# A change to a kernel

A Trainium2 kernel in raw Bass. Each change is traced through the code before it is run; then its result is given, and at the end why.

## The inputs

From the reference program:

~~~python
D_MODEL = 1024
BATCH = 1
SEQ = 512
DEPTH = 2
DEC_BATCH = 1
DEC_SEQ = 512
PAST_LEN = 128
N_META = 16
N_MIXERS = 2
N_ATTN_LAYERS = (DEPTH + 1) // 2
N_SSD_LAYERS = DEPTH // 2
EPS = 1e-6
MLA_HEADS = 16
QK_NOPE_DIM = 64
QK_ROPE_DIM = 32
QK_HEAD_DIM = QK_NOPE_DIM + QK_ROPE_DIM
V_HEAD_DIM = 64
Q_LORA_RANK = 384
KV_LORA_RANK = 256
ROPE_BASE = 10000.0
Q_BLOCK = 128
D_INNER = 2 * D_MODEL
SSD_HEAD_DIM = 64
SSD_HEADS = D_INNER // SSD_HEAD_DIM
SSD_GROUPS = 4
HEADS_PER_GROUP = SSD_HEADS // SSD_GROUPS
D_STATE = 128
D_CONV = 5
CONV_DIM = D_INNER + 2 * SSD_GROUPS * D_STATE
CHUNK = 128
META_PAD = CHUNK - N_META
FFN_HIDDEN = -(-8 * D_MODEL // (3 * 256)) * 256
kernel_name = 'hybrid_mla_ssd_encoder'
~~~

The reference program's inputs, by name, type and shape:

~~~text
x_prompt: float32 [1, 512, 1024]
x_sample: float32 [1, 512, 1024]
meta_tokens: float32 [16, 1024]
mix_norm: float32 [2, 1024]
ffn_norm: float32 [2, 1024]
mla_w_in: float32 [1, 1024, 672]
mla_q_norm: float32 [1, 384]
mla_kv_norm: float32 [1, 256]
mla_w_q_up: float32 [1, 384, 1536]
mla_w_kv_up: float32 [1, 256, 2048]
mla_q_head_norm: float32 [1, 96]
mla_k_head_norm: float32 [1, 96]
mla_w_out: float32 [1, 1024, 1024]
ssd_w_in: float32 [1, 1024, 5184]
ssd_conv_w: float32 [1, 5, 3072]
ssd_conv_b: float32 [1, 3072]
ssd_dt_bias: float32 [1, 2, 32]
ssd_a_log: float32 [1, 2, 32]
ssd_d: float32 [1, 32]
ssd_norm: float32 [1, 2048]
ssd_w_out: float32 [1, 2048, 1024]
ffn_w_gate: float32 [2, 1024, 2816]
ffn_w_up: float32 [2, 1024, 2816]
ffn_w_down: float32 [2, 2816, 1024]
final_norm: float32 [1024]
~~~

## The kernel

This version passes the check below. Parts that the changes do not touch are left out, as marked.

~~~python
import math
from contextlib import ExitStack, contextmanager
import numpy as np
import concourse.bass as bass
from concourse import mybir
F32 = mybir.dt.float32
F32R = mybir.dt.float32r
I32 = mybir.dt.int32
ALU = mybir.AluOpType
ACT = mybir.ActivationFunctionType
AX_X = mybir.AxisListType.X
AX_XY = mybir.AxisListType.XY
# ... lines 13 to 15 left out
SEQ = 512
NSEQ = 2
L = N_META + SEQ
T = NSEQ * L
# ... lines 20 to 22 left out
NB = 3
NT = T // NB
CB = NC // NB
KD = D_MODEL // P
EPS = 1e-6
HEADS, NOPE, ROPE, VD = 16, 64, 32, 64
QK = NOPE + ROPE
PAIRS = HEADS // 2
Q_RANK, KV_RANK = 384, 256
KQ, KKV = Q_RANK // P, KV_RANK // P
D_INNER, GROUPS, D_STATE, D_CONV, SHEADS, SP_ = 2048, 4, 128, 5, 32, 64
# ... lines 34 to 40 left out
F_STEPS = F_TILES // F_STEP
BLK = 8
CK = 128
CPS = SEQ // CK
# ... lines 45 to 47 left out
GC = HPG * SP_
SCAN = GROUPS * WIN
JOBS = 7
READS = 7
# ... lines 52 to 57 stand in the diff
TURN_BANKS = (4, 6, 7, 4)
LAST_TURN_BANKS = (0, 1, 3, 4)
CW = 106
KB = 5
KW = NSEQ * KB
# ... lines 63 to 90 left out
V_OUT = V_Z + Z_TILES
V_FFN1 = V_OUT + GROUPS * NSEQ * KD // 2
LAST_STEP = (0, 3, 4, 5, 1, 2, 6, 7)
KH = KD // 2
PRODUCT_PAIRS = 2 * (F_STEPS - 1)
SLOTS = 5
PLAIN = 2 * F_STEP
HG = 2 * F_STEP
GROUPS_DOWN = -(-F_TILES // HG)
V_DOWN = V_FFN1 + 2
S_A = V_DOWN % 2
BANK_A, BANK_B, BANK_C, BANK_D = (3, 4), 6, 7, 5
# ... lines 103 to 112 stand in the diff
QUADRANT = {2: 0, 7: 3, 4: 2, 3: 1}
TAPS = {1: (0, 0), 6: (1, 1), 7: (2, 3)}
def pair_units(u0, p):
    base = u0 + PLAIN + 6 * (p // 2)
    return (base, base + 4) if p % 2 == 0 else (base + 3, base + 5)
def step_down(u0, i):
    return u0 + PLAIN + 6 * i + 1 if i < F_STEPS - 1 else u0 + PLAIN + 6 * i
# ... lines 120 to 134 left out
class Again:
    def __init__(self, sem, given):
        self.sem, self.given = sem, given
    def at(self, n):
        return self.given + n
# ... lines 140 to 148 left out
    def want(self, sem, k=1):
        self.seen[sem.name] = self.seen.get(sem.name, 0) + k
        return self._value(0, sem)
    def ahead(self, sem, k=1):
        return self._value(0, sem) + k
    def adds(self, sem, k=1):
        self.made[sem.name] = self.made.get(sem.name, 0) + k
        return k
# ... lines 157 to 166 left out
        for which, counts in enumerate((self.seen, self.made)):
# ... lines 168 to 210 left out
def encoder(nc, tensors):
# ... lines 212 to 224 left out
    Wraw = [sb(f"Wraw{s}", [P, BLK, P]) for s in range(2)]
    Whi = [sb(f"Whi{s}", [P, BLK, P], F32R) for s in range(2)]
    Wlo = [sb(f"Wlo{s}", [P, BLK, P], F32R) for s in range(2)]
    H = sb("H", [P, KD, T])
# ... lines 229 to 231 left out
    SQ = sb("SQ", [P, T])
# ... lines 233 to 235 left out
    RMS = sb("RMS", [P, T])
# ... lines 237 to 255 left out
    with ExitStack() as s:
        UF = [sb(f"UF{k}", [P, KD, T], F32, s) for k in range(2)]
    Uhi, Ulo = sb("Uhi", [P, KD, T], F32R, low), sb("Ulo", [P, KD, T], F32R, low)
# ... lines 259 to 273 left out
    with ExitStack() as s:
        GATE, SILU, HID = (sb(n, [P, T], F32, s) for n in ("GATE", "SILU", "HID"))
# ... lines 276 to 278 left out
        with ExitStack() as s2:
            T1, T2, T3 = (sb(n, [P, 2, KH, SEQ], F32R, s2) for n in ("T1", "T2", "T3"))
        with ExitStack() as s2:
            TF1, TF2, TF3 = (sb(n, [P, 2, KH, SEQ], F32, s2) for n in ("TF1", "TF2", "TF3"))
            S1, S4 = (sb(n, [P, SEQ], F32, s2) for n in ("S1", "S4"))
# ... lines 284 to 314 left out
    with ExitStack() as s:
# ... lines 316 to 321 left out
        BCH1, CCH1 = (sb(n, [P, SEQ], F32, s) for n in ("BCH1", "CCH1"))
        GD = sb("GD", [P, CPS, CK], F32, s)
        LHS1 = sb("LHS1", [P, 2, SEQ], F32R, s)
        JUNK = sb("JUNK", [P, GC], F32, s)
        G = [sb(f"G{k}", [P, CPS, CK], F32, s) for k in range(2)]
    LHS, X, BCH, CCH = [LHS0, LHS1], [X0, X1], [BCH0, BCH1], [CCH0, CCH1]
    RAW = [Wraw[s][:, k * KH:(k + 1) * KH, :].rearrange("p k m -> p (k m)")
           for s in (S_A, 1 - S_A) for k in range(2)]
    R11, R12, R21, R22 = RAW
    OPHI, OPLO = ([W[s][:, k * KH:(k + 1) * KH, :].rearrange("p k m -> p (k m)")
                   for s in (S_A, 1 - S_A) for k in range(2)] for W in (Whi, Wlo))
# ... lines 333 to 338 stand in the diff
    HL = [T2[:].rearrange("p a (f h) n -> p (a f) (h n)", h=NSEQ), Ulo[:, 0:HG, 0:NSEQ * SEQ]]
    SQRING, FIRST_RING = (SS, SQ, GATE, SILU), (SS, SQ, KR[0], SSQ[1])
    TA, TB = ([t[:, k * GC:(k + 1) * GC] for k in range(2)] for t in (SQ, SS))
    KX = RMS[:, 0:GC]
# ... lines 343 to 347 left out
    PS = base.enter_context(nc.psum_tensor("PS", [P, 8, 512], F32))
# ... lines 349 to 362 left out
        return i % NSEQ * CPS + k
    def wide(ap, n):
        return ap.unsqueeze(2).broadcast_to([P, ap.shape[1], n])
    def behind(i, k):
# ... lines 367 to 372 stand in the diff
        if k in (5, 6, 7):
            t = {5: T1, 6: T2, 7: T3}[k]
            return t[:, 0], t[:, 1]
        if k == 4:
            return turned_half(Uhi), turned_half(Ulo)
        k0, s = {1: (0, 0), 2: (KH, 0), 3: (KH, 1)}[k]
        return tuple(ap[:, k0:k0 + KH, s * L + N_META:(s + 1) * L] for ap in (Uhi, Ulo))
    def bank_of(p, k):
        return {2: BANK_B, 5: BANK_C, 3: BANK_C}.get(k, BANK_A[p % 2])
    def real_group(b):
        return PS[:, NB * b:NB * b + NSEQ, 0:SEQ]
    raw_full = [sem(f"raw_full{s}") for s in range(2)]
    w_full = [sem(f"w_full{s}") for s in range(2)]
    w_free = [sem(f"w_free{s}") for s in range(2)]
    to_vector = [sem(f"to_vector{b}") for b in range(2)]
    to_scalar = [sem(f"to_scalar{b}") for b in range(2)]
    grp_free = [sem(f"grp_free{b}") for b in range(2)]
# ... lines 390 to 395 left out
    stat_full, row_ready = sem("stat_full"), sem("row_ready")
# ... lines 397 to 400 left out
    ks_ready, qs_ready = sem("ks_ready"), sem("qs_ready")
# ... lines 402 to 404 left out
    pt_vector, pt_scalar, rinv_ready = sem("pt_vector"), sem("pt_scalar"), sem("rinv_ready")
    ov_full, o_evicted, w_high = sem("ov_full"), sem("o_evicted"), sem("w_high")
    o_split = sem("o_split")
    gate_ready, silu_ready, hid_ready = sem("gate_ready"), sem("silu_ready"), sem("hid_ready")
# ... lines 409 to 425 left out
    proj_full, proj_taken, whi_ready = sem("proj_full"), sem("proj_taken"), sem("whi_ready")
# ... lines 427 to 433 left out
    prod_done, tapped = Again(sc_full, HEADS * KW), Again(nb_ready, HEADS * KW)
    quad_taken, quad_silu = Again(p_full, HEADS * KW), Again(pt_vector, HEADS * KW)
    sum_made, high_made, low_made = (Again(x, HEADS * KW) for x in (pt_scalar, rinv_ready, ov_full))
    quarter_in, quad_out = ([Again(x, 2 * 16) for x in x_in[k:k + 4]] for k in (0, 4))
# ... lines 438 to 443 stand in the diff
    u_half, third_full = [sem(f"u_half{s}") for s in range(NSEQ)], sem("third_full")
    block = base.enter_context(nc.Block())
    @block.sync
    def _(sp):
        c = Counts()
        def load(u, s):
            sp.dma_start(Wraw[s][:], w_d[u].rearrange("p (k m) -> p k m", m=P)
                         if isinstance(u, int) else
                         w_d[bass.ds(u, 1)].rearrange("o p (k m) -> p (o k) m", m=P)).then_inc(raw_full[s], 16)
        def load_z(group, q):
            u, v = V_Z + group * TILES_PER_GROUP, V_Z + group * TILES_PER_GROUP + q
            sp.wait_ge(w_full[v % 2], c.want(w_full[v % 2]))
            for k in range(2):
                sp.dma_start(Wraw[v % 2][:, k * HALF:(k + 1) * HALF, :],
                             w_d[u:u + HALF].rearrange("m p (k n) -> p k m n", n=P)[:, 2 * q + k])\
                    .then_inc(raw_full[v % 2], 16)
        def load_out(n):
            v, u = V_OUT + n, U0_SSD_OUT + n // (NSEQ * CPS) * CPS + n % CPS // 2
            sp.wait_ge(w_full[v % 2], c.want(w_full[v % 2]))
            at = n % 2 * HALF * P
            sp.dma_start(Wraw[v % 2][:].rearrange("p (j k) m -> p j (k m)", j=2),
                         w_d[u:u + 3:2].rearrange("j p n -> p j n")[:, :, at:at + HALF * P])\
                .then_inc(raw_full[v % 2], 16)
# ... lines 467 to 492 left out
        for u in range(2, U0_PAIR):
            sp.wait_ge(w_full[u % 2], c.want(w_full[u % 2]))
            load(u, u % 2)
        def load_qk(p):
            v = unit_qk(p)
            sp.wait_ge(w_full[v % 2], c.want(w_full[v % 2]))
            load(U0_PAIR + 4 * (p // 2) + 2 * (p % 2), v % 2)
        def load_v(g):
            v = unit_v(g)
            sp.wait_ge(w_full[v % 2], c.want(w_full[v % 2]))
            for e in range(2):
                sp.dma_start(Wraw[v % 2][:, e * KKV:(e + 1) * KKV, :],
                             w_d[U0_PAIR + 4 * g + 2 * e + 1].rearrange("p (k m) -> p k m", m=P)[:, 0:KKV, :])\
                    .then_inc(raw_full[v % 2], 16)
# ... lines 507 to 534 left out
        def load_units(u0, s0, n):
            with sp.Fori(0, n // 2) as i, \
# ... lines 537 to 539 left out
                for k in range(2):
                    s = (s0 + k) % 2
                    sp.wait_ge(w_full[s], c.want(w_full[s]))
                    load(i * 2 + (u0 + k), s)
            if n % 2:
                s = (s0 + n - 1) % 2
                sp.wait_ge(w_full[s], c.want(w_full[s]))
                load(u0 + n - 1, s)
        def load_last_step(u0, s0):
            for k, at in enumerate(LAST_STEP):
                s = (s0 + k) % 2
                sp.wait_ge(w_full[s], c.want(w_full[s]))
# ... lines 552 to 590 left out
        def load_quarter(p, q):
            sp.dma_start(RAW[q], w_d[pair_units(U0_FFN1, p)[q // 2]][:, q % 2 * SEQ:(q % 2 + 1) * SEQ])\
                .then_inc(quarter_in[q].sem, 16)
        def save_plain(k):
            sp.wait_ge(plain_hid.sem, plain_hid.at(k + 1))
            sp.dma_start(hid_d[k], HID[:, 0:NSEQ * SEQ]).then_inc(plain_out.sem, 16)
        def save_quadrant(p, q):
            sp.wait_ge(quad_taken.sem, quad_taken.at(taken(p, q)))
            sp.dma_start(hid_d[F_STEP * (p // 2 + 1) + q // 2, :, q % 2 * SEQ:(q % 2 + 1) * SEQ], HQ[q])\
                .then_inc(quad_out[q].sem, 16)
        def load_down(n):
            s = (V_DOWN + n) % 2
            if n >= HG * (GROUPS_DOWN - 1):
                load(step_down(U0_FFN1, F_STEPS - 1) + n % HG, s)
# ... lines 605 to 618 stand in the diff
                sp.wait_ge(down_added.sem, down_added.at(g - 1))
            for q in range(4):
                sp.wait_ge(quad_out[q].sem, quad_out[q].at(16 * min(2 * g + 1, F_STEPS - 1)))
            for k in range(min(HG, F_TILES - HG * g)):
                sp.dma_start(HL[g % 2][:, k, :].bitcast(F32), hid_d[HG * g + k]).then_inc(hid_in[k].sem, 16)
        load_units(U0_FFN1, V_FFN1, PLAIN)
        for s in (S_A, 1 - S_A):
            sp.wait_ge(w_full[s], c.want(w_full[s]))
            for q in (0, 1) if s == S_A else (2, 3):
                load_quarter(0, q)
# ... lines 629 to 635 stand in the diff
                load_quarter(p + 1, 0)
            if p and p % 2 == 0:
                save_quadrant(p - 1, 2)
            if more:
                sp.wait_ge(low_made.sem, low_made.at(AT[p, 7] + 1))
                load_quarter(p + 1, 2)
# ... lines 642 to 645 left out
            if more:
                sp.wait_ge(low_made.sem, low_made.at(AT[p, 4] + 1))
                load_quarter(p + 1, 3)
# ... lines 649 to 658 left out
        for n in range(2, F_TILES):
            sp.wait_ge(w_full[(V_DOWN + n) % 2], c.want(w_full[(V_DOWN + n) % 2]))
# ... lines 661 to 663 left out
        for k in range(KD):
            sp.wait_ge(out_ready, k + 1)
            sp.dma_start(real_half(out_d[k], 1), real_half(H[:, k, :], 1)).then_inc(out_done, 16)
        sp.wait_ge(out_done, 16 * NSEQ * KD)
    @block.gpsimd
    def _(pool):
        c = Counts()
        def split(s, loads=1):
            pool.wait_ge(raw_full[s], c.want(raw_full[s], 16 * loads))
            pool.wait_ge(w_free[s], c.want(w_free[s]))
            pool.tensor_tensor(Whi[s][:], Wraw[s][:], ones.unsqueeze(1).broadcast_to([P, BLK, P]), ALU.mult)\
                .then_inc(pool_steps, c.adds(pool_steps))
            pool.wait_ge(pool_steps, c.given(pool_steps))
            pool.tensor_tensor(Wlo[s][:], Wraw[s][:], Whi[s][:].bitcast(F32), ALU.subtract)\
                .then_inc(w_full[s], c.adds(w_full[s]))
# ... lines 679 to 694 left out
        pool.wait_ge(raw_full[s], c.want(raw_full[s], 32))
        pool.wait_ge(w_free[s], c.want(w_free[s]))
# ... lines 697 to 700 left out
        pool.tensor_tensor(Wlo[s][:, 0:2 * KKV], Wraw[s][:, 0:2 * KKV], Whi[s][:, 0:2 * KKV].bitcast(F32),
                           ALU.subtract).then_inc(w_full[s], c.adds(w_full[s]))
# ... lines 703 to 710 left out
        def low_part(n):
            s = (V_OUT + n) % 2
            pool.wait_ge(raw_full[s], c.want(raw_full[s], 16))
            pool.wait_ge(whi_ready, n + 1)
            pool.tensor_tensor(Wlo[s][:], Wraw[s][:], Whi[s][:].bitcast(F32), ALU.subtract)\
                .then_inc(w_full[s], c.adds(w_full[s]))
# ... lines 717 to 775 left out
            if n == 3:
                low_part(0)
        for n in range(SCAN - 2, SCAN + 3):
            c.want(raw_full[(V_OUT + n) % 2], 16)
# ... lines 780 to 789 stand in the diff
                pool.wait_ge(quarter_in[q].sem, quarter_in[q].at(16 * (p + 1)))
            pool.tensor_tensor(S1[:], R21, R22, ALU.add).then_inc(sum_made.sem, 1)
# ... lines 792 to 803 stand in the diff
                pool.wait_ge(prod_done.sem, prod_done.at(len(PRODUCTS) - 3 + 3 * n))
            split((V_DOWN + n) % 2, 2 if n < HG * (GROUPS_DOWN - 1) else 1)
        pool.wait_ge(factors_in, 1)
        for k in range(DVE_TILES, KD):
            pool.wait_ge(h_scaled, k - DVE_TILES + 1)
            h = real_half(H[:, k, :], 0)
            pool.tensor_tensor(h, h, real_half(RMS[:], 0), ALU.mult).then_inc(out_pool, 1)
    @block.tensor
    def _(pe):
        c = Counts()
        now = {"slot": None, "release": None}
        def mm(out, lhsT, rhs, start=True, stop=True):
            ins = pe.matmul(out, lhsT, rhs, start=start, stop=stop, skip_group_check=True)
            if now["release"] is not None:
                ins.then_inc(w_free[now["release"]], c.adds(w_free[now["release"]]))
                now["release"] = None
            return ins
        def enter_unit(u):
            s = u % 2
            pe.wait_ge(w_full[s], c.want(w_full[s]))
            now["release"], now["slot"] = now["slot"], s
        def product(out, blocks, Xhi, Xlo, kts, ready=None, inside=None):
# ... lines 826 to 836 left out
        def real_product(out, blocks, Xhi, Xlo, kts, at, ready=None, inside=None):
# ... lines 838 to 865 left out
        def factors_inside():
            pe.wait_ge(row_ready, c.want(row_ready))
# ... lines 868 to 880 left out
        for m in range(U_MLA_IN):
            enter_unit(m)
            pe.wait_ge(grp_free[m % 2], c.want(grp_free[m % 2]))
# ... lines 884 to 904 left out
        def project(out, s, blocks, kts, i0=0, i1=None):
            steps = [(blk, kt, W, X) for blk, kt in zip(blocks, kts) for W, X in ((Whi, Chi), (Whi, Clo), (Wlo, Chi))]
            i1 = len(steps) if i1 is None else i1
            for i in range(i0, i1):
                blk, kt, W, X = steps[i]
# ... lines 910 to 913 left out
        def project_k(p, s, bank=A_PREP):
            now["slot"] = unit_qk(p) % 2
            if s == 0:
                pe.wait_ge(w_full[now["slot"]], c.want(w_full[now["slot"]]))
# ... lines 918 to 931 left out
        def project_v(g, part, bank=A_PREP):
            s = unit_v(g) % 2
            if part == 0:
                pe.wait_ge(w_full[s], c.want(w_full[s]))
# ... lines 936 to 1087 left out
        for m in range(U_OUT):
            enter_unit(U0_OUT + m)
            pe.wait_ge(grp_free[m % 2], c.want(grp_free[m % 2]))
            product(group(m % 2), range(KD), Ohi, Olo, range(KD), o_split if m == 0 else None)\
                .then_inc(to_vector[m % 2], c.adds(to_vector[m % 2]))
        def feed_forward(u0, b0, meta):
            b = [b0]
            def grp():
                b[0] ^= 1
                return b[0] ^ 1
# ... lines 1098 to 1105 left out
            def column(u, ready=None, inside=None):
                g = grp()
                enter_unit(u)
                pe.wait_ge(grp_free[g], c.want(grp_free[g]))
                times_u(g, ready, inside).then_inc(to_vector[g], c.adds(to_vector[g]))
# ... lines 1111 to 1120 left out
            def last_tile(g, blocks, hi, lo):
# ... lines 1122 to 1128 left out
                ins.then_inc(to_vector[g], c.adds(to_vector[g]))
            def factor_product(t):
                p, k = PRODUCTS[t]
                bank, (hi, lo) = bank_of(p, k), operand(k)
                pe.wait_ge(low_made.sem, low_made.at(t + 1))
                if k == 1:
                    if p == 0:
                        pe.wait_ge(grp_free[1], c.ahead(grp_free[1]))
# ... lines 1137 to 1150 left out
                if p == 0 and k in (6, 5, 7, 4):
                    pe.wait_ge(t_ready.sem, t_ready.at({6: 1, 5: 2, 7: 3, 4: 4}[k]))
# ... lines 1153 to 1157 left out
                ins.then_inc(prod_done.sem, 1)
            def down_group(n):
                for m in range(KD):
# ... lines 1161 to 1163 left out
                    pe.wait_ge(grp_free[g], c.want(grp_free[g]))
                    if n == 0 and m == 1:
                        pe.wait_ge(quad_taken.sem, quad_taken.at(4 * PRODUCT_PAIRS))
# ... lines 1167 to 1174 left out
                    ins.then_inc(to_vector[g], c.adds(to_vector[g]))
            def down(u, hi=HIDhi, lo=HIDlo):
# ... lines 1177 to 1180 left out
                for m in range(KD):
# ... lines 1182 to 1184 left out
                    pe.wait_ge(grp_free[g], c.want(grp_free[g]))
# ... lines 1186 to 1188 left out
                    times_hid(g, [m * F_STEP % BLK + k for k in range(F_STEP)], hi, lo)\
                        .then_inc(to_vector[g], c.adds(to_vector[g]))
# ... lines 1191 to 1197 left out
            def after_real_tile(kt):
# ... lines 1199 to 1201 left out
                if kt == 5:
                    pe.wait_ge(row_ready, c.want(row_ready))
# ... lines 1204 to 1211 left out
            else:
                first, second = u0 % 2, (u0 + 1) % 2
                pe.wait_ge(w_full[first], c.want(w_full[first]))
                pe.wait_ge(grp_free[0], c.want(grp_free[0]))
                now["slot"] = first
                half_column(0, 0, u_half[0])
                pe.wait_ge(w_full[second], c.want(w_full[second]))
                pe.wait_ge(grp_free[1], c.want(grp_free[1]))
                now["slot"] = second
                half_column(3, 0)
                now["slot"] = first
                half_column(1, 1, u_half[1]).then_inc(to_vector[0], c.adds(to_vector[0]))
                now["slot"] = second
                half_column(4, 1, None, first_free).then_inc(to_vector[1], c.adds(to_vector[1]))
# ... lines 1226 to 1233 stand in the diff
                for n in range(GROUPS_DOWN - 1):
                    down_group(n)
                down(V_DOWN + HG * (GROUPS_DOWN - 1), HH[1], HL[1])
                return b[0]
            per = 2 * F_STEP + 2
            with pe.Fori(0, F_STEPS - 2) as i, \
                    c.rounds(F_STEPS - 2, i,
                             {w_full[0]: 3, w_full[1]: 3, grp_free[0]: 6, grp_free[1]: 6, hid_split: F_STEP},
                             {w_free[0]: 3, w_free[1]: 3, to_vector[0]: 6, to_vector[1]: 6}):
                column(u0 + 2 * F_STEP)
                down(u0 + 2 * F_STEP + 1)
                for k in range(1, 2 * F_STEP):
                    column(u0 + 2 * F_STEP + 2 + k)
# ... lines 1247 to 1256 left out
        pe.wait_ge(grp_free[b], c.want(grp_free[b]))
        product(group(b), range(KD), Uhi, Ulo, range(KD), u_ready).then_inc(to_scalar[b], c.adds(to_scalar[b]))
# ... lines 1259 to 1281 left out
        for t in range(CONV_TILES):
            g = (other(b), b)[t % 2]
            enter_unit(U0_SSD_IN + t)
            pe.wait_ge(grp_free[g], c.want(grp_free[g]))
# ... lines 1286 to 1301 left out
            ins.then_inc(to_vector[g], c.adds(to_vector[g]))
        for g in range(2):
            pe.wait_ge(grp_free[g], c.ahead(grp_free[g]))
        pe.wait_ge(xt_taken, 2 * (Z_TILES + GROUPS))
        def cumulative_sums():
# ... lines 1307 to 1315 left out
            mm(PS[:, 6, 0:WINS * SHEADS], lower, A[:, 1].rearrange("p w h -> p (w h)")).then_inc(tab_full, 1)
# ... lines 1317 to 1527 left out
    def _(act):
# ... lines 1529 to 1711 left out
        for k in range(KD):
            act.dma_start(H[:, k, :], x_d[k]).then_inc(x_in[k], 16)
        gain_and_squares("ffn0", lambda k: act.wait_ge(h_ready, c.want(h_ready)))
        def take_factors():
            act.wait_ge(spread_full, c.want(spread_full))
            act.activation(real(RMS[:]), PS[:, 6:8, :], ACT.Copy).then_inc(spread_taken, c.adds(spread_taken))
# ... lines 1718 to 1722 left out
            act.sem_inc(rms_ready, 1)
# ... lines 1724 to 1729 left out
        def feed_forward(n):
            def silu():
                act.wait_ge(gate_ready, c.want(gate_ready))
                act.activation(SILU[:, 0:n], GATE[:, 0:n], ACT.Silu).then_inc(silu_ready, c.adds(silu_ready))
            def split(k, hi=HIDhi):
                act.wait_ge(hid_ready, c.want(hid_ready))
                act.activation(hi[:, k, 0:n], HID[:, 0:n], ACT.Copy).then_inc(hid_hi, c.adds(hid_hi))
# ... lines 1737 to 1766 left out
        act.sem_inc(grp_free[0], 1)
        act.sem_inc(dt_raw, 1)
# ... lines 1769 to 1789 left out
        for t in range(CONV_TILES + 1):
# ... lines 1791 to 1796 left out
            if t < KD:
                act.dma_start(saved_d[t], H[:, t, :]).then_inc(h_saved, 16)
# ... lines 1799 to 1825 left out
        act.activation(RWhi[:].rearrange("p (b n) -> p b n", b=2), PS[:, 6:8, :], ACT.Copy).then_inc(rows_hi, 1)
# ... lines 1827 to 1830 left out
        def raw_given(n):
            s = (V_OUT + n) % 2
            loads = sum(u % 2 == s for u in range(U0_PAIR)) + sum(u % 2 == s for u in range(U0_OUT, V_Z))
            loads += sum(unit_qk(p) % 2 == s for p in range(PAIRS)) + 2 * sum(unit_v(g) % 2 == s for g in range(PAIRS // 2))
            return 16 * (loads + Z_TILES + n // 2 + 1)
        def high_part(n):
            s = (V_OUT + n) % 2
# ... lines 1838 to 1843 stand in the diff
        def half(n, h):
            return M[n % 2][:, h * HALF:(h + 1) * HALF, :].rearrange("p h l -> p (h l)")
        def take_decays(n):
            for h in range(2):
# ... lines 1848 to 1850 left out
                act.activation(half(n, h), PS[:, 2 * h, :], ACT.Copy).then_inc(l_ready, 1)
# ... lines 1852 to 1855 left out
        def take_bc(i):
# ... lines 1857 to 1860 left out
            act.activation(G[i % 2][:].rearrange("p c l -> p (c l)"), PS[:, 5, :], ACT.Copy).then_inc(g_ready, 1)
# ... lines 1862 to 1877 left out
        def take_back(j):
            act.dma_start(HB[j % HBACK][:], real_half(saved_d[j % KD], j // KD)).then_inc(h_back[j % HBACK], 16)
# ... lines 1880 to 1912 left out
        for m in range(KD):
            if m + SOON - 1 < KD:
                high_half(0, m + SOON - 1)
            if m % 2 == 0:
                high_part(SCAN - 2 + m // 2)
# ... lines 1918 to 1922 left out
        high_part(SCAN + 2)
        last_squares()
        act.wait_ge(sq_by[0], c.want(sq_by[0]))
# ... lines 1926 to 1931 stand in the diff
            act.wait_ge(gate_ready, c.want(gate_ready))
            act.activation(SILU[:, 0:NSEQ * SEQ], GATE[:, 0:NSEQ * SEQ], ACT.Silu)\
                .then_inc(silu_ready, c.adds(silu_ready))
        def high_operand(made, at, hi, exact):
            act.wait_ge(made.sem, made.at(at))
            act.activation(hi, exact, ACT.Copy).then_inc(t_high.sem, 1)
        def high_factor(j):
            p, k = PRODUCTS[j]
            if j < 3:
                act.wait_ge(third_full, 1)
            else:
                act.wait_ge(prod_done.sem, prod_done.at(max(j - SLOTS, 0) + 1))
            if k in (1, 2, 4):
                q = {1: 0, 2: 1, 4: 3}[k]
# ... lines 1946 to 1952 stand in the diff
            act.wait_ge(prod_done.sem, prod_done.at(t + 1))
            if p % 2:
                if p == 1:
# ... lines 1956 to 1958 left out
            elif p:
                act.wait_ge(quad_taken.sem, quad_taken.at(taken(p - 1, q)))
            elif q < 2:
                act.wait_ge(silu_ready, c.given(silu_ready))
            else:
                act.wait_ge(plain_hid.sem, plain_hid.at(F_STEP))
            act.activation((SG, HQ)[p % 2][q], PS[:, BANK_A[p % 2], :], ACT.Copy).then_inc(tapped.sem, 1)
# ... lines 1966 to 1968 left out
        high_operand(t1_made, KH, T1[:, 0], TF1[:, 1])
        plain_silu()
        high_operand(t2_made, KH, T2[:, 0], TF2[:, 1])
# ... lines 1972 to 1988 stand in the diff
                high_factor(3)
                high_factor(4)
            for x in silus.get(t, ()):
                quadrant_silu(*x)
        assert max(silus) < len(PRODUCTS)
# ... lines 1994 to 1999 stand in the diff
        for k in range(KD - 1):
            act.wait_ge(h_ready, c.want(h_ready))
            if k >= 4:
# ... lines 2003 to 2005 left out
        for s in range(NSEQ):
            act.wait_ge(h_half, s + 1)
            act.activation(real_half(SQRING[1][:], s), real_half(H[:, KD - 1, :], s), ACT.Square).then_inc(sq_half, 1)
        act.wait_ge(sq_full, c.given(sq_full))
        act.wait_ge(sq_half, NSEQ)
        for k in range(DVE_TILES, KD):
            h = real_half(H[:, k, :], 0)
            act.activation(h, h, ACT.Copy, scale=col("final", k)).then_inc(h_scaled, 1)
        act.wait_ge(tail_spread, 1)
        act.activation(real_half(RMS[:], 0), PS[:, 6, :], ACT.Copy).then_inc(factors_in, 1)
        for k in (0, 1, 4, 2, 5, 3, 6, 7):
# ... lines 2017 to 2020 left out
            act.dma_start(real_half(out_d[k], 0), real_half(H[:, k, :], 0)).then_inc(out_done, 16)
        act.wait_ge(out_done, 16 * NSEQ * KD)
    @block.vector
    def _(vec):
# ... lines 2025 to 2040 left out
        def low_u(k, gain):
            vec.wait_ge(hi_ready, c.want(hi_ready))
            vec.scalar_tensor_tensor(Ulo[:, k, :], H[:, k, :], col(gain, k), Uhi[:, k, :].bitcast(F32),
                                     ALU.mult, ALU.subtract).then_inc(u_ready, c.adds(u_ready))
# ... lines 2045 to 2068 left out
        def step(ins):
            ins.then_inc(vec_steps, c.adds(vec_steps))
            vec.wait_ge(vec_steps, c.given(vec_steps))
# ... lines 2072 to 2077 left out
        for m in range(KQ + KKV):
            vec.wait_ge(hi_ready, c.want(hi_ready))
            gain = col("q_norm", m) if m < KQ else col("kv_norm", m - KQ)
            vec.scalar_tensor_tensor(Clo[:, m, :], CF[m % 2][:], gain, Chi[:, m, :].bitcast(F32),
                                     ALU.mult, ALU.subtract).then_inc(u_ready, c.adds(u_ready))
# ... lines 2083 to 2308 left out
        def feed_forward(b0, after, meta):
# ... lines 2310 to 2312 left out
            rms = banks(RMS[:]) if meta else real(RMS[:])
            def grp():
                b[0] ^= 1
                return b[0] ^ 1
# ... lines 2317 to 2406 left out
        for at, n, bank, x in ((0, WIN, 7, 0), (WIN, NSEQ, 6, 2 * SHEADS)):
# ... lines 2408 to 2466 left out
        at = WINS * SHEADS
# ... lines 2468 to 2571 left out
        def low_rows(r, j):
            vec.wait_ge(t_hi, CPS * r + j + 1)
            vec.scalar_tensor_tensor(YTlo[:, j, :], PS[:, turn_bank(r, j), :],
                                     col("ssd_norm", r // NSEQ * TILES_PER_GROUP + j),
                                     YThi[:, j, :].bitcast(F32), ALU.mult, ALU.subtract).then_inc(t_taken, 1)
# ... lines 2577 to 2585 left out
        def half_factor(s):
# ... lines 2587 to 2589 left out
            vec.sem_inc(row_ready, 1)
# ... lines 2591 to 2614 left out
        def low_weights_out(n):
            s = (V_OUT + n) % 2
            vec.wait_ge(whi_ready, n + 1)
            vec.tensor_tensor(Wlo[s][:], Wraw[s][:], Whi[s][:].bitcast(F32), ALU.subtract)\
                .then_inc(w_full[s], c.adds(w_full[s]))
# ... lines 2620 to 2702 left out
        def turned(dst, k, of, sub):
            return vec.scalar_tensor_tensor(dst, of, col("ffn1", k), sub, ALU.mult, ALU.subtract)
        def first_difference(k):
            vec.wait_ge(b11_ready.sem, b11_ready.at(k + 1))
            turned(TF1[:, 1, k, :], k, real_half(H[:, k, :], 1), TF3[:, 1, k, :])\
                .then_inc(t1_made.sem, 1)
        def second_difference(k):
# ... lines 2710 to 2722 stand in the diff
        def take_quadrant(p, q):
            k = {0: 2, 3: 7, 2: 4, 1: 3}[q]
            of, at, by = PS[:, BANK_C if q == 3 else bank_of(p, k), :], (SG, HQ)[p % 2][q], real_half(RMS[:], q % 2)
            ps = PS[:, BANK_D, :] if q == 3 else of
            vec.wait_ge(prod_done.sem, prod_done.at(AT[p, k] + 1))
# ... lines 2728 to 2738 left out
        def low_hidden(n, k):
            vec.wait_ge(down_high.sem, down_high.at(HG * n + k + 1))
            vec.tensor_tensor(HL[n % 2][:, k, :], HL[n % 2][:, k, :].bitcast(F32), HH[n % 2][:, k, :].bitcast(F32),
                              ALU.subtract).then_inc(down_ready.sem, 1)
        def add_down(m, g, final):
            vec.wait_ge(to_vector[g], c.want(to_vector[g]))
            ins = vec.tensor_tensor(real(H[:, m, :]), real(H[:, m, :]), real_group(g), ALU.add)
            if final:
                step(ins)
                vec.sem_inc(grp_free[g], 1)
                vec.sem_inc(h_ready, 1)
            else:
                ins.then_inc(grp_free[g], c.adds(grp_free[g]))
        rms = real(RMS[:])
        gate_, hid_, silu_ = (seqs(t[:, 0:NSEQ * SEQ]) for t in (GATE, HID, SILU))
# ... lines 2754 to 2757 left out
        vec.sem_inc(row_ready, 1)
# ... lines 2759 to 2761 left out
        second_difference(1)
        vec.wait_ge(rms_ready, c.want(rms_ready))
        vec.wait_ge(to_vector[0], c.want(to_vector[0]))
        step(vec.tensor_tensor(gate_, real_group(0), rms, ALU.mult))
# ... lines 2766 to 2794 stand in the diff
            take_quadrant(p, 3)
            if p == PRODUCT_PAIRS - 1:
                low_hidden(0, 0)
                low_hidden(0, 1)
            take_quadrant(p, 2)
            if p == PRODUCT_PAIRS - 1:
# ... lines 2801 to 2804 left out
        for n in range(GROUPS_DOWN - 1):
# ... lines 2806 to 2810 left out
            vec.wait_ge(grp_free[0], c.given(grp_free[0]))
            vec.wait_ge(grp_free[1], c.given(grp_free[1]))
            vec.sem_inc(down_added.sem, 1)
# ... lines 2814 to 2818 left out
        for s, ready in enumerate((tail_half, to_vector[b])):
            vec.wait_ge(ready, c.want(ready))
            h = real_half(H[:, KD - 1, :], s)
            vec.tensor_tensor(h, h, PS[:, NB * b + s, 0:SEQ], ALU.add).then_inc(h_half, 1)
# ... lines 2823 to 2828 left out
        vec.sem_inc(row_ready, 1)
# ... lines 2830 to 2956 left out
~~~

## The check

Each version is built for the chip and then run in the instruction-level simulator with its race detector on. The run must end, and the outputs must be finite and agree with the reference within bounds. A version can fail by a data race, a semaphore race, a deadlock, NaN or inf, wrong values, a read of memory that it has not written, or a refusal by the build. The simulator fills memory that was never written with NaN and refuses most reads of bytes that still belong to an earlier tile. The race detector takes semaphore waits and drains, with what follows from them, as order. Queue order serves between TensorE's matmuls and transposes, except in the row-tile case below; on another engine it does not order a compute instruction's write after an earlier compute instruction's read, whatever the distance. It also counts as data races, when nothing orders them, two engines on one PSUM bank and 32-partition quadrant, reads included; two matmuls from different row tiles of one tiling mode into one bank and quadrant; and two Pool instructions in which different Q7 cores both read or both write the same 16 partitions, the cores being counted from each operand's start partition. A wait on an engine's compute instruction covers its earlier compute instructions. Most reads of SBUF or PSUM bytes last written under another tensor's name are refused, padding included.

## Change 1, to the kernel above

~~~diff
--- before.py
+++ after.py
@@ -52,6 +52,8 @@
 YSLOTS = 5
 HBACK = 4
 SUMS_TO_FFN1 = 6
+ROWS_TO_FFN1 = 6
+WHI_TO_FFN1 = 36
 DVE_TILES = 4
 FACTOR_BANKS = (2, 5)
 SOON = 4
@@ -103,10 +105,13 @@
 def product_order():
     order = []
     for p in range(PRODUCT_PAIRS):
+        if p == PRODUCT_PAIRS - 1:
+            order += [(p, 1), (p - 1, 4), (p, 6), (p - 1, 3), (p, 5), (p, 7), (p, 2)]
+            continue
         order.append((p, 1))
         if p:
             order += [(p - 1, 4), (p - 1, 3)]
-        order += [(p, k) for k in ((6, 5, 2, 7) if p == PRODUCT_PAIRS - 1 else (2, 6, 5, 7))]
+        order += [(p, k) for k in (2, 6, 5, 7)]
     return order + [(PRODUCT_PAIRS - 1, 4), (PRODUCT_PAIRS - 1, 3)]
 PRODUCTS = product_order()
 AT = {x: t for t, x in enumerate(PRODUCTS)}
@@ -333,6 +338,7 @@
     OPHI.insert(2, OPS[:, 0])
     OPLO.insert(2, OPS[:, 1])
     FACTOR = {1: R11, 2: R12, 3: S4[:], 4: R22, 5: S1[:], 6: R11, 7: R21}
+    FIRST_S2 = SQ[:, 0:SEQ]
     SG = [t[:, k * SEQ:(k + 1) * SEQ] for t in (GATE, SILU) for k in range(2)]
     HQ = [t[:, k * SEQ:(k + 1) * SEQ] for t in (HID, SQ) for k in range(2)]
     HH = [T1[:].rearrange("p a (f h) n -> p (a f) (h n)", h=NSEQ), Uhi[:, 0:HG, 0:NSEQ * SEQ]]
@@ -367,6 +373,8 @@
         return STB[:, k if i % 2 == 0 else CPS - 2 - k, :]
     def real_half(ap, s):
         return ap[:, s * L + N_META:(s + 1) * L]
+    def factor(j):
+        return FIRST_S2 if PRODUCTS[j] == (0, 6) else FACTOR[PRODUCTS[j][1]]
     def turned_half(ap):
         return ap[:, 0:KH, L + N_META:2 * L]
     def operand(k):
@@ -438,6 +446,7 @@
     b11_ready, t1_made, t2_made, t3_made = (Again(x, HEADS) for x in (k_hi, k_lo, q_hi, q_lo))
     t4_made, t_high = Again(q_turned, HEADS), Again(qs_ready, HEADS)
     t_ready, third_taken = Again(k_squared, HEADS), Again(kr_taken, HEADS)
+    b12_free = Again(ks_ready, PAIRS)
     plain_hid, plain_out = Again(q_squared, NSEQ * HEADS), Again(trig_in, 3 * 16)
     hid_in = [Again(ks_out, PAIRS * 16), Again(ks_in, (HEADS - 1) * 16), *(Again(x, GROUPS * 16) for x in bc_out)]
     down_high, down_ready, down_added = Again(o_evicted, HEADS * KW), Again(prep_full, len(PREP)), Again(prep_taken, len(PREP))
@@ -605,14 +614,14 @@
                 return
             for k in range(2):
                 if n < 2:
-                    sp.wait_ge(low_made.sem, low_made.at(AT[PRODUCT_PAIRS - 1, ((6, 2), (7, 4))[n][k]] + 1))
+                    sp.wait_ge(low_made.sem, low_made.at(AT[PRODUCT_PAIRS - 1, ((5, 2), (7, 4))[n][k]] + 1))
                 sp.dma_start(Wraw[s][:, k * HALF:(k + 1) * HALF, :].rearrange("p k m -> p (k m)"),
                              w_d[step_down(U0_FFN1, 2 * (n // HG) + k) + n % HG // 2]
                              [:, n % 2 * HALF * P:(n % 2 + 1) * HALF * P]).then_inc(raw_full[s], 16)
         def load_hidden(g):
             if g == 0:
                 sp.wait_ge(plain_out.sem, plain_out.at(16 * F_STEP))
-                sp.wait_ge(prod_done.sem, prod_done.at(AT[PRODUCT_PAIRS - 1, 5] + 1))
+                sp.wait_ge(prod_done.sem, prod_done.at(AT[PRODUCT_PAIRS - 1, 6] + 1))
             elif g == 1:
                 sp.wait_ge(prod_done.sem, prod_done.at(len(PRODUCTS)))
             else:
@@ -629,7 +638,11 @@
         save_plain(0)
         for p in range(PRODUCT_PAIRS):
             more = p + 1 < PRODUCT_PAIRS
-            if more:
+            if p == 0:
+                for q in range(2):
+                    sp.wait_ge(low_made.sem, low_made.at(AT[0, q + 1] + 1))
+                    load_quarter(1, q)
+            elif more:
                 sp.wait_ge(sum_made.sem, sum_made.at(4 * p + 4))
                 load_quarter(p + 1, 1)
                 sp.wait_ge(low_made.sem, low_made.at(AT[p, 6] + 1))
@@ -780,10 +793,16 @@
         for s in range(2):
             c.want(w_free[s])
         pool.wait_ge(sum_ready, SUMS_TO_FFN1)
-        split((V_FFN1 + 3) % 2)
+        pool.wait_ge(row_ready, ROWS_TO_FFN1)
+        s = (V_FFN1 + 3) % 2
+        c.want(raw_full[s], 16)
+        c.want(w_free[s])
+        pool.wait_ge(whi_ready, WHI_TO_FFN1)
+        pool.tensor_tensor(Wlo[s][:], Wraw[s][:], Whi[s][:].bitcast(F32), ALU.subtract)\
+            .then_inc(w_full[s], c.adds(w_full[s]))
         def low_factor(j):
             pool.wait_ge(high_made.sem, high_made.at(j + 1))
-            pool.tensor_tensor(OPLO[j % SLOTS], FACTOR[PRODUCTS[j][1]], OPHI[j % SLOTS].bitcast(F32), ALU.subtract)\
+            pool.tensor_tensor(OPLO[j % SLOTS], factor(j), OPHI[j % SLOTS].bitcast(F32), ALU.subtract)\
                 .then_inc(low_made.sem, 1)
         def factor_sums(p):
             for q in range(4):
@@ -792,12 +811,20 @@
             pool.wait_ge(sum_made.sem, sum_made.at(4 * p + 1))
             pool.tensor_tensor(R21, R11, R21, ALU.subtract).then_inc(sum_made.sem, 1)
             pool.wait_ge(sum_made.sem, sum_made.at(4 * p + 2))
-            pool.tensor_tensor(R11, S1[:], R11, ALU.subtract).then_inc(sum_made.sem, 1)
+            s2 = R11 if p else FIRST_S2
+            pool.tensor_tensor(s2, S1[:], R11, ALU.subtract).then_inc(sum_made.sem, 1)
+        def fourth_sum(p):
             pool.wait_ge(sum_made.sem, sum_made.at(4 * p + 3))
-            pool.tensor_tensor(S4[:], R12, R11, ALU.subtract).then_inc(sum_made.sem, 1)
+            if p:
+                pool.wait_ge(low_made.sem, low_made.at(AT[p - 1, 3] + 1))
+            pool.tensor_tensor(S4[:], R12, R11 if p else FIRST_S2, ALU.subtract).then_inc(sum_made.sem, 1)
+        factor_sums(0)
+        fourth_sum(0)
         for j, (p, k) in enumerate(PRODUCTS):
-            if k == 6:
+            if k == 6 and p:
                 factor_sums(p)
+            if p and k == (5 if p == PRODUCT_PAIRS - 1 else 6):
+                fourth_sum(p)
             low_factor(j)
         for n in range(F_TILES):
             if n < 2:
@@ -1226,8 +1253,20 @@
                 enter_unit(u0 + 2)
                 real_product(PS[:, 6:8, :], range(KD), Uhi, Ulo, range(KD), lambda n: n * L + N_META, None,
                              after_real_tile).then_inc(third_full, 1)
-            column(u0 + 3)
-            if not meta:
+            if meta:
+                column(u0 + 3)
+            else:
+                g = grp()
+                enter_unit(u0 + 3)
+                pe.wait_ge(grp_free[g], c.want(grp_free[g]))
+                for s, kts in ((1, range(KH)), (1, range(KH, KD)), (0, range(KD))):
+                    for kt in kts:
+                        for p, (W, X) in enumerate(((Whi, Uhi), (Whi, Ulo), (Wlo, Uhi))):
+                            ins = mm(PS[:, NB * g + s, :], W[now["slot"]][:, kt, :], real_half(X[:, kt, :], s),
+                                     start=(kt == 0 and p == 0), stop=(kt == KD - 1 and p == 2))
+                    if s and kts[0] == 0:
+                        ins.then_inc(b12_free.sem, 1)
+                ins.then_inc(to_vector[g], c.adds(to_vector[g]))
                 for t in range(len(PRODUCTS)):
                     factor_product(t)
                 b[0] = 0
@@ -1838,6 +1877,8 @@
             act.wait_ge(raw_full[s], raw_given(n))
             if n == SCAN + 2:
                 act.wait_ge(first_free, 1)
+            elif n == SCAN + 3:
+                act.wait_ge(row_ready, ROWS_TO_FFN1)
             elif n >= 2:
                 act.wait_ge(proj_full, 2 * (n - 1))
             act.activation(Whi[s][:], Wraw[s][:], ACT.Copy).then_inc(whi_ready, 1)
@@ -1926,6 +1967,7 @@
         for k in range(KH):
             act.activation(TF3[:, 1, k, :], real_half(H[:, k, :], 0), ACT.Copy, scale=col("ffn1", k))\
                 .then_inc(b11_ready.sem, 1)
+        high_part(SCAN + 3)
         act.wait_ge(spread_full, c.want(spread_full))
         act.activation(real(RMS[:]), PS[:, 2:6:3, :], ACT.Copy).then_inc(rms_ready, c.adds(rms_ready))
         def plain_silu():
@@ -1946,7 +1988,7 @@
                 act.wait_ge(quarter_in[q].sem, quarter_in[q].at(16 * (p + 1)))
             else:
                 act.wait_ge(sum_made.sem, sum_made.at(4 * p + {5: 1, 7: 2, 6: 3, 3: 4}[k]))
-            act.activation(OPHI[j % SLOTS], FACTOR[k], ACT.Copy).then_inc(high_made.sem, 1)
+            act.activation(OPHI[j % SLOTS], factor(j), ACT.Copy).then_inc(high_made.sem, 1)
         def tap(t):
             p, k = PRODUCTS[t]
             q = TAPS[k][1]
@@ -1972,17 +2014,16 @@
         high_factor(0)
         high_factor(1)
         plain_silu()
+        high_factor(2)
         high_operand(t3_made, 1, T3[:, 0], TF3[:, 1])
-        high_factor(2)
+        high_operand(t4_made, KH, turned_half(Uhi), turned_half(UF[1]))
         silus = {}
         for p in range(0, PRODUCT_PAIRS, 2):
-            for q, k, later in ((0, 2, 2), (3, 7, 3), (2, 4, 2), (1, 3, 2)):
+            for q, k, later in ((0, 2, 2), (3, 7, 3), (2, 4, 2), (1, 3, 2)) if p else ((0, 2, 5), (3, 7, 3), (2, 4, 2), (1, 3, 2)):
                 silus.setdefault(AT[p, k] + later, []).append((p, q))
         for t, (p, k) in enumerate(PRODUCTS):
             if t and t + SLOTS - 1 < len(PRODUCTS):
                 high_factor(t + SLOTS - 1)
-            if t == 3:
-                high_operand(t4_made, 1, turned_half(Uhi), turned_half(UF[1]))
             if k in TAPS:
                 tap(t)
             if t == 0:
@@ -1994,6 +2035,8 @@
         for n in range(GROUPS_DOWN):
             for k in range(min(HG, F_TILES - HG * n)):
                 act.wait_ge(hid_in[k].sem, hid_in[k].at(16 * (n + 1)))
+                if n == 0 and k == 0:
+                    act.wait_ge(prod_done.sem, prod_done.at(AT[PRODUCT_PAIRS - 1, 5] + 1))
                 if n > 1 and k == 0:
                     act.wait_ge(down_added.sem, down_added.at(n - 1))
                 act.activation(HH[n % 2][:, k, :], HL[n % 2][:, k, :].bitcast(F32), ACT.Copy).then_inc(down_high.sem, 1)
@@ -2710,13 +2753,9 @@
             vec.wait_ge(t1_made.sem, t1_made.at(k + 1))
             turned(TF2[:, 1, k, :], KH + k, real_half(H[:, KH + k, :], 1), TF1[:, 1, k, :])\
                 .then_inc(t2_made.sem, 1)
-        def fourth_difference():
-            f = turned_half(UF[1])
-            vec.wait_ge(t_ready.sem, t_ready.at(1))
-            for k in range(KH):
-                ins = turned(f[:, k, :], KH + k, real_half(H[:, KH + k, :], 0), T2[:, 0, k, :].bitcast(F32))
-            step(ins)
-            vec.tensor_tensor(f, f, T2[:, 1].bitcast(F32), ALU.subtract).then_inc(t4_made.sem, 1)
+        def fourth_difference(k):
+            turned(turned_half(UF[1])[:, k, :], KH + k, real_half(H[:, KH + k, :], 0), TF2[:, 1, k, :])\
+                .then_inc(t4_made.sem, 1)
         def low_operand(n, hi, exact, lo):
             vec.wait_ge(t_high.sem, t_high.at(n))
             vec.tensor_tensor(lo, exact, hi.bitcast(F32), ALU.subtract).then_inc(t_ready.sem, 1)
@@ -2766,29 +2805,33 @@
         vec.sem_inc(grp_free[0], 1)
         vec.sem_inc(gate_ready, 1)
         vec.wait_ge(to_vector[1], c.want(to_vector[1]))
-        step(vec.tensor_tensor(hid_, real_group(1), rms, ALU.mult))
-        vec.sem_inc(grp_free[1], 1)
+        step(vec.tensor_tensor(real_group(1), real_group(1), rms, ALU.mult))
         second_difference(2)
         second_difference(3)
         vec.wait_ge(silu_ready, c.want(silu_ready))
-        vec.tensor_tensor(hid_, hid_, silu_, ALU.mult).then_inc(plain_hid.sem, 1)
+        step(vec.tensor_tensor(hid_, real_group(1), silu_, ALU.mult))
+        vec.sem_inc(grp_free[1], 1)
+        vec.sem_inc(plain_hid.sem, 1)
         vec.wait_ge(third_full, 1)
         step(vec.tensor_tensor(gate_, PS[:, 6:8, :], rms, ALU.mult))
         vec.sem_inc(third_taken.sem, 1)
         vec.sem_inc(gate_ready, 1)
         vec.wait_ge(t2_made.sem, t2_made.at(KH))
-        vec.tensor_tensor(TF3[:, 1], TF2[:, 1], TF3[:, 1], ALU.subtract)\
-            .then_inc(t3_made.sem, 1)
+        vec.tensor_tensor(TF3[:, 1], TF2[:, 1], TF3[:, 1], ALU.subtract).then_inc(t3_made.sem, 1)
+        vec.wait_ge(b12_free.sem, b12_free.at(1))
+        for k in range(KH):
+            fourth_difference(k)
+        vec.wait_ge(t4_made.sem, t4_made.at(KH))
         low_operand(2, T2[:, 0], TF2[:, 1], T2[:, 1])
         low_operand(1, T1[:, 0], TF1[:, 1], T1[:, 1])
         low_operand(3, T3[:, 0], TF3[:, 1], T3[:, 1])
         vec.wait_ge(to_vector[0], c.want(to_vector[0]))
-        fourth_difference()
+        step(vec.tensor_tensor(real_group(0), real_group(0), rms, ALU.mult))
+        vec.wait_ge(silu_ready, c.want(silu_ready))
         vec.wait_ge(plain_out.sem, plain_out.at(16))
-        step(vec.tensor_tensor(hid_, real_group(0), rms, ALU.mult))
+        step(vec.tensor_tensor(hid_, real_group(0), silu_, ALU.mult))
         vec.sem_inc(grp_free[0], 1)
-        vec.wait_ge(silu_ready, c.want(silu_ready))
-        vec.tensor_tensor(hid_, hid_, silu_, ALU.mult).then_inc(plain_hid.sem, 1)
+        vec.sem_inc(plain_hid.sem, 1)
         low_operand(4, turned_half(Uhi), turned_half(UF[1]), turned_half(Ulo))
         for p in range(PRODUCT_PAIRS):
             take_quadrant(p, 0)
~~~

### Trace

1. The hunks, in order.
- Constants `ROWS_TO_FFN1` = 6 and `WHI_TO_FFN1` = 36.
- `product_order`: the last pair becomes 1, (p-1,4), 6, (p-1,3), 5, 7, 2.
- `FIRST_S2` = SQ[:, 0:512], and `factor(j)` picks it for (0,6).
- `b12_free` reuses ks_ready.
- sync: load_down and load_hidden waits change; quarters 0 and 1 of pair 1 load earlier.
- pool: the u0+3 high part moves to act; sums of pair 0 are hoisted; S4 moves to `fourth_sum`.
- PE: u0+3 runs s=1 first and increments `b12_free` once.
- act: high_part(SCAN+3), `factor(j)`, T4 high earlier, later silu, a wait before HH.
- vector: T4 reads TF2, and PSUM is scaled in place.

2. Sizes. FFN_HIDDEN = 2816 gives 22 tiles. PLAIN units u0..u0+3 as gate, up, gate, up fit F_STEP = 2, so F_STEPS = 11, PRODUCT_PAIRS = 20 and 140 products. The pool's `len(PRODUCTS) - 3 + 3 * n` is 137 for n = 0. Products 137, 138, 139 use slots 2, 3, 4, so slots 0 and 1 (Whi/Wlo of S_A) are free then. The new order keeps 7 entries for p=19 plus the two trailing ones, so 140 still holds.

3. Unit u0+3 weights. V_FFN1 = V_OUT + 32, so 36 = n+1 with n = 35 = SCAN+3, given SCAN = 32. `raw_given(35)` adds one 16 per unit per slot, as for n = 34. The pool's `c.want(raw_full[s], 16)` and `c.want(w_free[s])` keep its counts. Does act overwrite Whi while PE still reads u0+1 from that slot? The w_free wait is gone; what stands in is `act.wait_ge(row_ready, ROWS_TO_FFN1)`, with the same wait on pool. Vector increments row_ready for the FFN1 rows after PE's statistics products, and PE printed half_column(4, ...) before the third unit that waits on row_ready at kt 5. Where the statistics matmul sits, and that the sixth increment is FFN1's, are on omitted lines. The printed neighbours are consistent with it (SUMS_TO_FFN1 is also 6).

4. Does that act wait block anything? Act has already issued the b11 copies, which vector needs for first_difference. Vector increments row_ready before it waits on `rms_ready`. The load of u0+3 waits only on w_full of u0+1. No cycle.

5. Sync p=0. The load of quarter 0 of pair 1 overwrites R11 at low_made 1. Pool now runs factor_sums(0) and fourth_sum(0) before low_factor(0); the third sum goes to FIRST_S2, so R11 stays raw. R11's readers are these sums, high_factor(0) and low_factor(0), all before low_made 1, since a wait on an engine's compute instruction covers its earlier compute instructions. Quarter 1 waits for low_made 2, after S4 = R12 - FIRST_S2 and (0,2). Quarter 0 is not loaded twice: the old load lies under the `elif more`.

6. Is SQ free for FIRST_S2? Its earlier use is the FFN1 square ring, whose sums precede row_ready 6, which pool awaits. Its next writer is HQ[2], at take_quadrant(1,2), after prod_done of (1,4); that follows low_made of (0,6), hence act's and pool's reads. SQ is written by pool under its own name before act waits `sum_made` 3. S1 and S4 are now written before third_full, but after whi_ready 36 and row_ready 6, so after the out-projection that fed the statistics.

7. Later pairs on pool. At p=1, order (1,1), (0,4), (0,3), (1,2), (1,6): fourth_sum(1) waits low_made of (0,3), already issued, so S4 is free. At p=19: factor_sums(19) at (19,6) needs quarter 3, whose load waits for (18,4), which is earlier. S4 is rewritten only at (19,5), after (18,3). Act's high_factor(19,6) needs sum 4·19+3, made before pool's low_factor waits for it. It closes.

8. T4. UF[1] overlays Ulo. Vector's fourth_difference writes Ulo kt 0..3 of s=1 after `b12_free` 1. PE's first pass is s=1, kt 0..3, with all three of (Whi,Uhi), (Whi,Ulo), (Wlo,Uhi), and increments on its last matmul. The later passes read s=1 kt 4..7 and s=0 only. Act overwrites Uhi's turned half after t4_made KH = 4, which follows b12_free. start is set at kt 0 for each bank and stop at kt 7, so the split pass does not restart bank NB*g+1. If ks_ready were not left at PAIRS = 8 the wait would be off; its users are omitted.

9. TF2 and T2[:,1] share bytes. T4 reads TF2 exact; low_operand(2) writes T2[:,1] later, after vector waits t4_made KH, which orders the same-engine write behind those reads. Value: the old form subtracted T2 high then low; the new one subtracts TF2 once, the same quantity. t_high order stays T1, T2, T3, T4; t_ready order stays 2, 1, 3, 4, matching {6:1, 5:2, 7:3, 4:4}.

10. Vector's PSUM in place. `real_group(1)` times rms takes one PSUM input and one SBUF input and writes fp32, which the Trainium skill's PSUM page allows. `step` waits before it is read again, and grp_free[1] comes only after hid_. Factor product (0,1) waits for grp_free[1] before using bank 3. Could silu hold this up? plain_silu 1 follows T1 high, which needs first differences only. For the second, act runs high_factor 0 and 1 (quarters, third_full) and then gate_ready; no product is needed, so group 0 also drains. The second SILU write waits on gate_ready, made after the first hid_ step.

11. Last pair. load_hidden(0) writes T2 after (19,6), T2's last reader; HH[0] is T1 and act waits for (19,5), its last. load_down half R11 waits low_made (19,5), after fourth_sum(19) read R11 and R12; R12 waits (19,2). Bank 7: (18,3) precedes (19,5), so vector can take (18,1) before it. Vector's takes remain 0, 3, 2, 1; (19,7) finishing before (19,2) only makes data early. PE's bank waits per product are omitted; their named conditions are all reachable.

12. Silus. (0,0) moves to t = 6, then 7, 8, 9, so quad_silu's order stays 0, 3, 2, 1. For p=18 the offsets land on (19,6), (18,3) and (19,7), ascending.

13. The riskiest new access is act's Whi write for u0+3 without w_free; `act.wait_ge(row_ready, ROWS_TO_FFN1)` closes it, subject to the unseen count. The early R11 reload is closed by pool order before low_made 1. No fault is met on the printed lines; the forecast is a pass, with a data race the main alternative.

Verdict before the run: it passes the check (chance of passing: 76 in 100).

### Result

The version passed the check. It also gave the right result on a Trainium2 chip.

## Why change 1 passed

A near version failed with a data race:

~~~text
RaceCondition: Single-core race (core 0)
READ(S4) without proper synchronization with prior op WRITE(S4) which is Pool instruction #655, but this READ is only synchronized with Pool instructions through #654.
Prior Instruction I-2210 :  PL TensorTensor wait:S[pt_scalar]>=239 out=[dt.float32@S4_set:[[512, 128], [1, 512]]] in=[dt.float32@Wraw1_set+512:[[1024, 128], [1, 512]], dt.float32@Wraw1_set:[[1024, 128], [1, 512]]] op=AluOpType.subtract  update:S[pt_scalar]++1
[cut]
~~~

From that version to this one:

~~~diff
--- before.py
+++ after.py
@@ -615,5 +615,5 @@
             for k in range(2):
                 if n < 2:
-                    sp.wait_ge(low_made.sem, low_made.at(AT[PRODUCT_PAIRS - 1, ((6, 2), (7, 4))[n][k]] + 1))
+                    sp.wait_ge(low_made.sem, low_made.at(AT[PRODUCT_PAIRS - 1, ((5, 2), (7, 4))[n][k]] + 1))
                 sp.dma_start(Wraw[s][:, k * HALF:(k + 1) * HALF, :].rearrange("p k m -> p (k m)"),
                              w_d[step_down(U0_FFN1, 2 * (n // HG) + k) + n % HG // 2]
@@ -814,10 +814,16 @@
             s2 = R11 if p else FIRST_S2
             pool.tensor_tensor(s2, S1[:], R11, ALU.subtract).then_inc(sum_made.sem, 1)
+        def fourth_sum(p):
             pool.wait_ge(sum_made.sem, sum_made.at(4 * p + 3))
-            pool.tensor_tensor(S4[:], R12, s2, ALU.subtract).then_inc(sum_made.sem, 1)
+            if p:
+                pool.wait_ge(low_made.sem, low_made.at(AT[p - 1, 3] + 1))
+            pool.tensor_tensor(S4[:], R12, R11 if p else FIRST_S2, ALU.subtract).then_inc(sum_made.sem, 1)
         factor_sums(0)
+        fourth_sum(0)
         for j, (p, k) in enumerate(PRODUCTS):
             if k == 6 and p:
                 factor_sums(p)
+            if p and k == (5 if p == PRODUCT_PAIRS - 1 else 6):
+                fourth_sum(p)
             low_factor(j)
         for n in range(F_TILES):
~~~

The riskiest place is `S4`, which holds factor 3. In the last pair the new order is `(p, 1), (p - 1, 4), (p, 6), (p - 1, 3), (p, 5)`, so the sums for product (19,6) come before product (18,3) has read the old `S4`.

The near version wrote `S4` inside `factor_sums`, at (19,6). Its message fits: `pt_scalar` starts at 16 × 10 = 160, and 239 − 160 = 79 = 4·19 + 3, so the write is pair 19's fourth sum. The reader is not named. It is likely Scalar's `high_factor` for (18,3): its last sum wait, 79 for (19,6), covers only the third sum, and its own wait for 76 is older.

Here `fourth_sum(19)` runs at (19,5), after `low_factor` for (18,3), and waits on `low_made.at(AT[p - 1, 3] + 1)`. That low part follows `high_made`, so both reads of the old `S4` are done. Since this sum now reads `R11` later, the reload of `R11` waits on (19,5) instead of (19,6). The fault without that second edit was not run.

In the kernel before the change, (18,3) stood ahead of (19,6), which protected `S4`. The deciding rule: a write that replaces a buffer's contents must be ordered after the reads of the old contents; the message shows that the read and the write of `S4` were not ordered.

The trace in hindsight. Step 7 decided it: "S4 is rewritten only at (19,5), after (18,3)" is the very point on which the near version failed, and step 11 closed the matching `R11` reload. The counts of 20 pairs, 140 products and 4·19+3 hold on recount. Step 12 names three of the four landings for pair 18; the first falls on (18,5). Steps 3, 6, 8 and 11 leaned on left-out lines: the row_ready count, the writer of `HQ[2]`, the users of ks_ready, and PE's bank waits. The pass settles these for the checker. Step 13 ranked the `Whi` write above `S4`.

To carry over. When a product order is changed so that one pair's sums move ahead of the previous pair's last product, list every buffer those sums overwrite and check that both the high and the low reads of its old contents come first. If a sum is then moved later, move the reload of its inputs with it.
